# Modulated two-block network with retention, gated recurrence and feed-forward layers

A Trainium2 kernel in Tile, and a series of changes to it. Each change is traced through the code, then its result is given.

The kernel keeps activations and weights as pairs of float32r tiles, a rounded part and its remainder, and `mm3g` forms each product from three matmuls into a PSUM bank. Weights arrive through `wraw` in two `raw` slots, and ACT and DVE split them into two `hi` and two `lo` slots. PE runs in the order of the code, and `filler` slips pieces of the modulation projections between the main matmuls. At the end of a layer, `tail` builds a `Plan` of timed steps for the closing matmuls, norms, transposes and the next layer's first products; the plan's emission order becomes the order on PE, ACT and DVE. Tile supplies the semaphores and releases a slot when all accesses to its tile are done.

## The inputs

The reference program's inputs, by name, type and shape:

~~~text
x: float32 [1, 512, 1024]
c: float32 [1, 1024]
ctx: float32 [1, 256, 1024]
c_ctx: float32 [1024]
ada_w: float32 [2, 1024, 6144]
ada_b: float32 [2, 6144]
norm_g: float32 [2, 4, 1024]
ret_w_in: float32 [1, 1024, 6144]
ret_w_out: float32 [1, 2048, 1024]
ret_decay: float32 [1, 2, 4]
ret_gn: float32 [1, 2048]
hg_w_in: float32 [1, 1024, 5120]
hg_w_out: float32 [1, 1024, 1024]
hg_lb: float32 [2, 1024]
hg_gn: float32 [1, 1024]
m2_w_in: float32 [0, 1024, 5184]
m2_w_out: float32 [0, 2048, 1024]
m2_conv_w: float32 [0, 3, 3072]
m2_conv_b: float32 [0, 3072]
m2_dt_bias: float32 [0, 2, 32]
m2_a_log: float32 [0, 2, 32]
m2_d: float32 [0, 32]
m2_gn: float32 [0, 2048]
ffn_w_up: float32 [2, 1024, 5632]
ffn_conv_w: float32 [2, 3, 2816]
ffn_conv_b: float32 [2, 2816]
ffn_w_down: float32 [2, 2816, 1024]
~~~

## The kernel

This version passes the check below. Parts that the changes do not touch are left out, as marked.

~~~python
from collections import deque
from contextlib import ExitStack
import numpy as np
import concourse.bass as bass
import concourse.tile as tile
from concourse import mybir
F32 = mybir.dt.float32
F32R = mybir.dt.float32r
U8 = mybir.dt.uint8
AF = mybir.ActivationFunctionType
ALU = mybir.AluOpType
P = 128
D = 1024
NF = 8
TL = 512
TC = 256
T = TL + TC
W = 256
EPS = 1e-6
FT = 22
TINY = 1e-37
LAT = slice(0, TL)
CTX = slice(TL, T)
ALL = slice(None)
BOTH = [(0, 0), (256, 0), (512, 1)]
LATENT = BOTH[:2]
class Step:
    def __init__(self, eng, cost, deps, rank, emit, slack):
        self.eng, self.cost, self.deps, self.rank, self.emit, self.slack = eng, cost, deps, rank, emit, slack
        self.end = None
class Plan:
    def __init__(self):
        self.steps = []
    def add(self, eng, cost, deps, rank, emit, slack=0.0):
        self.steps.append(Step(eng, cost, list(deps), rank, emit, slack))
        return self.steps[-1]
    def run(self):
        free = {"PE": 0.0, "ACT": 0.0, "DVE": 0.0, "SP": 0.0}
        left = list(self.steps)
        now = 0.0
        while left:
            ready = lambda s: max([d.end + 0.1 + s.slack for d in s.deps], default=0.0)
            known = [s for s in left if all(d.end is not None for d in s.deps)]
            for eng in free:
                can = [s for s in known if s.eng == eng and ready(s) <= now and free[eng] <= now]
                if can:
                    s = min(can, key=lambda s: s.rank)
                    s.emit()
                    s.end = free[eng] = now + s.cost
                    left.remove(s)
                    known.remove(s)
            known = [s for s in left if all(d.end is not None for d in s.deps)]
            nxt = [max(ready(s), free[s.eng]) for s in known]
            if left:
                now = max(now, min(nxt))
class Net:
    def __init__(self, es, tc, t):
        self.tc, self.nc, self.t = tc, tc.nc, t
        pool = lambda name, **kw: es.enter_context(tc.tile_pool(name=name, bufs=1, **kw))
        self.cp = pool("const")
        self.wp = pool("weights")
        self.up = pool("acts")
        self.dp = pool("scratch", space=bass.MemoryType.DRAM)
        self.pm = pool("psum", space=bass.MemoryType.PSUM)
    def acc(self, name, n=512):
        return self.pm.tile([P, 512], F32, tag="mm", name=name, bufs=6)[:, :n]
    def sml(self, name, n=512):
        return self.pm.tile([P, 512], F32, tag="sc", name=name, bufs=2)[:, :n]
    def const(self, name, dt=F32, pool=None, eng=None):
        ap = self.t[name]
        tl = (pool or self.cp).tile(list(ap.shape), dt, name="c_" + name)
        (eng or self.nc.scalar).dma_start(tl, ap)
        return tl
    def split(self, hi, lo, raw, eng=None):
        self.nc.scalar.activation(hi, raw, AF.Copy)
        (eng or self.nc.vector).tensor_tensor(lo, raw, hi.bitcast(F32), ALU.subtract)
    def wraw(self, srcs, kn, n, name):
        raw = self.wp.tile([P, kn, n], F32, tag="raw", name="r" + name, bufs=2)
        o = 0
        for s in srcs:
            self.nc.sync.dma_start(raw[:, :, o : o + s.shape[2]], s)
            o += s.shape[2]
        return raw
    def weights(self, srcs, kn, n, name, eng=None):
        raw = self.wraw(srcs if isinstance(srcs, list) else [srcs], kn, n, name)
        hi = self.wp.tile([P, kn, n], F32R, tag="hi", name="h" + name, bufs=2)
        lo = self.wp.tile([P, kn, n], F32R, tag="lo", name="l" + name, bufs=2)
        step = 1 if n == 512 else 2
        for k in range(0, kn, step):
            ks = slice(k, k + step)
            self.split(hi[:, ks], lo[:, ks], raw[:, ks], eng)
        return hi, lo
    def mm3g(self, outs, ks):
        nc = self.nc
        n = 3 * len(ks)
        for o, s in outs:
            i = 0
            for lh, ll, rh, rl in ks:
                for a, b in ((lh, rh), (lh, rl), (ll, rh)):
                    nc.tensor.matmul(o, a, b[:, s], start=(i == 0), stop=(i == n - 1))
                    i += 1
                yield 3 * o.shape[1]
    def mm3(self, outs, ks):
        for _ in self.mm3g(outs, ks):
            pass
    def colsum(self, out, parts):
        for j, a in enumerate(parts):
            self.nc.tensor.matmul(out, self.ones, a, start=(j == 0), stop=(j == len(parts) - 1))
    def newton(self, r, ssum):
        self.refine(r[:, 0:1], r[:, 1:2], ssum, D)
    def rstd(self, r, w, ssum, n):
        self.nc.scalar.activation(r, ssum, AF.Abs_reciprocal_sqrt, bias=self.eps, scale=1.0 / n)
        return self.refine(r, w, ssum, n)
    def refine(self, r, w, ssum, n):
        nc = self.nc
        nc.vector.tensor_tensor(w, r, r, ALU.mult)
        nc.vector.scalar_tensor_tensor(w, ssum, n * EPS, w, ALU.add, ALU.mult)
        nc.vector.scalar_tensor_tensor(r, w, -3.0 * n, r, ALU.add, ALU.mult)
        return r
    def setup(self):
# ... lines 121 to 124 left out
        self.ones = cp.tile([P, P], F32, name="ones")
        nc.vector.memset(self.ones, 1.0)
        self.sc = cp.tile([P, NF, 32], F32, name="sc")
# ... lines 128 to 130 left out
        self.mod = [cp.tile([P, 6, NF, 2], F32, name=f"mod{i}") for i in range(2)]
        self.rows = cp.tile([P, 2, 256], F32, name="rows")
        self.eps = cp.tile([P, 1], F32, name="eps")
        nc.vector.memset(self.eps, EPS)
        self.mv = {}
        self.gains = {k: self.dp.tile([2, D], F32, name=f"gain{k[0]}{k[1]}") for k in ((0, 2), (0, 5), (1, 2), (1, 5))}
        self.fill, self.acc_due, self.fin_due = deque(), None, None
    def small_params(self, tmp):
        nc, cp = self.nc, self.cp
        dec = self.const("ret_decay", eng=nc.sync)
        mk = lambda nm: cp.tile([P, 8], F32, name="lg_" + nm)
# ... lines 142 to 167 left out
        mk = lambda nm: cp.tile([P, NF], F32, name="lb_" + nm)
# ... lines 169 to 179 left out
        self.lb = m
    def ada_mm(self, nm, raw, c):
        nc = self.nc
        rows = self.rows[:, c % 2]
# ... lines 184 to 190 left out
    def ada_bias(self, i, s, pt, fs):
        n = fs.stop - fs.start
        self.nc.vector.tensor_tensor(self.mod[i][:, s, fs], pt.rearrange("p (f v) -> p f v", v=2),
                                     self.ada_b[:, i, s, fs].unsqueeze(2).broadcast_to([P, n, 2]), ALU.add)
    def ada_src(self, i, s, c):
        w = self.t["ada_w"][i].rearrange("(k p) n -> p k n", p=P)
        return w[:, :, s * D + c * 256 : s * D + c * 256 + 256]
# ... lines 198 to 211 left out
    def ada(self, i, s, spread=False):
        nc = self.nc
        scr = self.dp.tile([1 if spread else 4, 2, D], F32, name=f"ascr{i}_{s}")
        rows = self.rows
        load = lambda c: self.wraw([self.ada_src(i, s, c)], NF, 256, f"ada{i}_{s}_{c}")
        def part(c):
            rw = self.ada_mm(f"{i}_{s}_{c}", load(c), c)
            for v in range(2):
                nc.scalar.dma_start(scr[:, v, c * 256 : c * 256 + 256], rw[v:P:32, :])
        def weigh(c):
            raw = load(c)
            for v in range(2):
                for k in range(NF):
                    a = self.sc[:, k, v : v + 1]
                    if k == 0:
                        nc.vector.tensor_scalar(rows[:, v], raw[:, k], a, None, ALU.mult)
                    else:
                        nc.vector.scalar_tensor_tensor(rows[:, v], raw[:, k], a, rows[:, v], ALU.mult, ALU.add)
# ... lines 230 to 238 left out
        def finish():
            n = 16 if spread else 64
            g = self.cp.tile([64, P], F32, tag="arow", name=f"arow{i}_{s}")[:n]
# ... lines 242 to 264 left out
    def gain_rows(self, i, s, g, n):
        nc = self.nc
        tab = self.cp.tile([16, 2, P], F32, tag="gtab", name=f"gtab{i}_{s}")
        nc.scalar.dma_start(tab, self.t["gain_tab"][i, s // 5])
        ps = self.sml(f"adag{i}_{s}", P)[0:16]
        nc.tensor.matmul(ps, self.rsel[:n], g, start=True, stop=True)
        nc.vector.tensor_tensor(tab[:, 0], ps, tab[:, 0], ALU.add)
        nc.vector.scalar_tensor_tensor(tab[:, 0], tab[:, 0], -0.5 / D, tab[:, 1], ALU.mult, ALU.mult)
        nc.scalar.dma_start(self.gains[i, s].rearrange("v (f c) -> (v f) c", c=P), tab[:, 0])
    def ada_end(self):
        self.filler(len(self.fill))
        for f in (self.acc_due, self.fin_due):
            if f:
                f()
        self.acc_due = self.fin_due = None
    def filler(self, n):
        for _ in range(n):
            if self.fill:
                self.fill.popleft()()
            elif self.acc_due:
                self.acc_due()
                self.acc_due = None
            elif self.fin_due:
                self.fin_due()
                self.fin_due = None
    def modvec(self, i, which):
# ... lines 291 to 295 left out
        o = self.cp.tile([P, NF, 2], F32, name=f"mv{i}{which}")
# ... lines 297 to 299 left out
    def ubuf(self, shape, dt, name):
        return self.up.tile(shape, dt, tag="u", name=name, bufs=4)
    def new_u(self, name):
        return [self.ubuf([P, 4, T], F32R, f"u{name}{j}") for j in range(4)]
    def uhl(self, u, k, s=ALL):
        return u[k // 4][:, k % 4, s], u[2 + k // 4][:, k % 4, s]
    def norm_in(self, nm, chunk, hsrc, mods, u, big, tmp, late):
# ... lines 307 to 312 left out
        hc, sums = hx[:, :NF], hx[:, NF:]
        nc.sync.dma_start(hc, hsrc.rearrange("(f p) t -> p f t", p=P)[:, :, cs])
        yield "dma"
        for p in range(4):
            q = pair(sums, p // 2) if p % 2 == 0 else tmp(f"qh{p}{nm}").rearrange("p (a t) -> p a t", a=2)
            nc.scalar.activation(q, pair(hc, p), AF.Square)
            if p % 2:
                nc.vector.tensor_tensor(pair(sums, p // 2), pair(sums, p // 2), q, ALU.add)
        yield "sq_h"
        ps = self.sml(f"npsh{nm}", W)
        nc.vector.tensor_tensor(pair(sums, 0), pair(sums, 0), pair(sums, 1), ALU.add)
        self.colsum(ps, [sums[:, j] for j in range(2)])
        r = tmp(f"rh{nm}")
        rb = self.rstd(r[:, :W], r[:, W:], ps, D).unsqueeze(1).broadcast_to([P, 2, W])
        yield "norm_h"
        for p in range(4):
            (nc.gpsimd if p > 1 else nc.vector).tensor_tensor(pair(hc, p), pair(hc, p), rb, ALU.mult)
        yield "unit"
        A = mods()
        for p in range(4):
            uu = [pair(u[j + p // 2][:, :, cs], p % 2) for j in (0, 2)]
            for f in range(2):
                x, a = hc[:, 2 * p + f], A[:, 2 * p + f, v : v + 1]
                nc.scalar.activation(uu[0][:, f], x, AF.Copy, scale=a)
                nc.vector.scalar_tensor_tensor(uu[1][:, f], x, a, uu[0][:, f].bitcast(F32), ALU.mult, ALU.subtract)
            yield f"u{p}"
        for p in range(4):
            self.modulate(pair(hc, p), pair(A, p), pair(late(), p), v)
            self.split(*(pair(u[j + p // 2][:, :, cs], p % 2) for j in (0, 2)), pair(hc, p))
        yield "late"
    def handover(self, nm, y, hsrc, gain, mods, u, hdst, nb, big, tmp):
        nc = self.nc
        per = y[0].shape[1]
        hx = [big([P, 3, D], F32, f"hx{nm}{j}") for j in range((nb + 2) // 3)]
        if nb % 3:
            g = hx[-1][:, 2:3]
        else:
            g = big([P, 3, D], F32, "gr" + nm)[:, 0:2]
        small = lambda n, w: self.cp.tile([P, w], F32, tag=f"sm{w}", name=f"{n}{nm}", bufs=12)
        rows = hsrc.rearrange("(b p) d -> p b d", p=P)
        for j, x in enumerate(hx):
            n = min(3, nb - 3 * j)
            nc.sync.dma_start(x[:, :n], rows[:, 3 * j : 3 * j + n])
        for v in range(g.shape[1]):
            nc.scalar.dma_start(g[:, v], self.gains[gain][v : v + 1].broadcast_to([P, D]))
        yb = lambda b: y[b // per][:, b % per]
        hb = lambda b: hx[b // 3][:, b % 3]
        if u is not None:
            A, B = mods()
        def norms(b, tails):
# ... lines 363 to 366 left out
            def evac(c):
                if not c:
                    ss[0] = small(f"ss{b}", 4)
                nc.vector.tensor_tensor(yb(b)[:, half(c)], tails[c].ps, yb(b)[:, half(c)], ALU.add)
            def square(c):
                nc.scalar.activation(tmp(f"sq{nm}{b}{c}"), yb(b)[:, half(c)], AF.Square, accum_out=ss[0][:, c : c + 1])
            def start(d, x):
                d[0] = small(f"{'rq'[d is q]}{b}", 2)
                nc.scalar.activation(d[0][:, 0:1], x, AF.Abs_reciprocal_sqrt, bias=self.eps, scale=1.0 / D)
            sq = []
            for c in range(2):
                e = add("DVE", 0.67, [tails[c]], (pr, 0), lambda c=c: evac(c))
                tails[c].freed = e
                sq.append(add("ACT", 0.75, [e], (pr, 1), lambda c=c: square(c)))
            n = add("DVE", 0.16, sq, (-1,), lambda: nc.vector.tensor_tensor(ss[0][:, 2:3], ss[0][:, 0:1], ss[0][:, 1:2],
                                                                            ALU.add))
            n = add("ACT", 0.28, [n], (-1,), lambda: start(r, ss[0][:, 2:3]))
            n = add("DVE", 0.55, [n], (-1,), lambda: self.newton(r[0], ss[0][:, 2:3]))
            if u is None:
                for c in range(2):
                    cs = half(c)
                    n = add("DVE", 1.35, [n], (pr, 2), lambda cs=cs: (
                        nc.vector.scalar_tensor_tensor(yb(b)[:, cs], yb(b)[:, cs], r[0][:, 0:1], g[:, v, cs],
                                                       ALU.mult, ALU.mult),
# ... lines 391 to 401 left out
            def diag():
                dg[0] = self.cp.tile([P, P], F32, tag="diag", name=f"dg{nm}{b}", bufs=4)
                nc.vector.tensor_scalar(dg[0], self.ident, q[0][:, 0:1], None, ALU.mult)
            n = add("DVE", 0.25, [n], (-1,), diag)
            return n, dg
        def turn(pr, ready):
            add, v, cs = self.plan.add, int(pr == 2), slice(pr * W, pr * W + W)
            done = []
            for j in range(4):
                ps = {}
                def cross(j=j, ps=ps):
                    ps[0] = self.sml(f"tr{nm}{pr}{j}").rearrange("p (f t) -> p f t", f=2)
                    for f in range(2):
                        for z, (_, dg) in enumerate(ready):
                            k = 2 * j + f
                            nc.tensor.matmul(ps[0][:, f, z * P : z * P + P], hb(2 * pr + z)[:, k * P : k * P + P], dg[0],
                                             start=True, stop=True)
                x = yb(2 * pr + j // 2).rearrange("p (f t) -> p f t", f=4)[:, j % 2 * 2 : j % 2 * 2 + 2]
                hi, lo = (u[z + j // 2][:, j % 2 * 2 : j % 2 * 2 + 2, cs] for z in (0, 2))
                def mod(j=j, ps=ps, x=x):
                    for f in range(2):
                        k = 2 * j + f
                        nc.scalar.activation(x[:, f], ps[0][:, f], AF.Identity, scale=A[:, k, v : v + 1],
                                             bias=B[:, k, v : v + 1])
                prev = self.cross[-2:][:1] if len(self.cross) > 1 else []
                t = add("PE", 0.45, [n for n, _ in ready] + prev, (0,), cross, 1.0)
                m = add("ACT", 0.95, [t], (pr, 4), mod)
                self.cross.append(m)
                e = add("ACT", 0.62, [m], (pr, 5), lambda hi=hi, x=x: nc.scalar.activation(hi, x, AF.Copy))
                done.append(add("DVE", 0.67, [e], (pr, 6), lambda hi=hi, lo=lo, x=x: nc.vector.tensor_tensor(
                    lo, x, hi.bitcast(F32), ALU.subtract)))
            return done
        return norms, turn
    @staticmethod
    def to(g, *labels):
        for label in labels:
            for x in g:
                if x == label:
                    break
    def modulate(self, x, A, B, v):
        for f in range(2):
            self.nc.gpsimd.tensor_scalar(x[:, f], x[:, f], A[:, f, v : v + 1], B[:, f, v : v + 1], ALU.mult, ALU.add)
    def evac(self, y, b, c, ps, first):
        per = y[0].shape[1]
        dst = y[b // per][:, b % per, c * 512 : c * 512 + 512]
        if first:
            self.nc.scalar.activation(dst, ps, AF.Copy)
        else:
            self.nc.vector.tensor_tensor(dst, ps, dst, ALU.add)
    def tail(self, w, x, y, nb, mk, nxt, mid=None):
        self.plan, self.cross = Plan(), []
        add = self.plan.add
        norms, turn = mk(nb)
        def part(step, b, c, kr):
            if step.ps is None:
                step.ps = self.acc(f"tl{self.uid()}")
            for k in kr:
                xh, xl = (z[:, b * P : b * P + P] for z in x(k))
                for z, (l, r) in enumerate(((xh, w[c][0]), (xh, w[c][1]), (xl, w[c][0]))):
                    self.nc.tensor.matmul(step.ps, l, r[:, k], start=(k == 0 and z == 0), stop=(k == 3 and z == 2))
        order = [(b, c) for b in range(nb - 2) for c in range(2)] + [(nb - 2 + b, c) for c in range(2) for b in range(2)]
        n0 = 2 if mid is None else 4
        parts = []
        def begin(st, b, c, kr):
            st.emit = lambda: part(st, b, c, kr)
        for n, (b, c) in enumerate(order):
            st = add("PE", 2.73 if n >= n0 else 2.05, [], (1, n + (n >= n0) * 20), None)
            st.ps = None
            begin(st, b, c, range(4) if n >= n0 else range(3))
            parts.append(st)
        before = [] if mid is None else [add("PE", 0.5, [], (1, 18), lambda: self.filler(mid))]
        last = list(parts)
        for n, (b, c) in enumerate(order[:n0]):
            st = add("PE", 0.68, [parts[n]], (1, 19, n), None)
            def rest(n=n, b=b, c=c):
                part(parts[n], b, c, range(3, 4))
                last[n].ps = parts[n].ps
            st.emit = rest
            last[n] = st
        by = {e: last[n] for n, e in enumerate(order)}
        ready = [norms(b, [by[b, c] for c in range(2)]) for b in range(nb)]
        for n in range(6, len(order)):
            parts[n].deps.append(last[n - 6].freed)
        outs = None
        if nxt:
            outs = self.lead(*nxt[0](), nxt[1](), BOTH if nb == 6 else LATENT,
                             [turn(p, ready[2 * p : 2 * p + 2]) for p in range(nb // 2)],
                             [by[nb - 1, c] for c in range(2)], [p.freed for p in last[-6:]], before)
        with self.tc.manual_schedule(engines={mybir.EngineType.Activation, mybir.EngineType.DVE}):
            self.plan.run()
        return outs and outs()
    def uid(self):
        self.n_uid = getattr(self, "n_uid", 0) + 1
        return self.n_uid
    def lead(self, specs, ctx, u, chunks, us, freed, banks, before):
        add, nc = self.plan.add, self.nc
        wt, need, pl, pc = [], [], [], [None] * 4
        for z, (srcs, name) in enumerate(specs):
            raw, hl = [], []
            got = add("SP", 0.1, before, (0,), lambda raw=raw, srcs=srcs, name=name: raw.append(
                self.wraw(srcs, NF, 256, name)))
            wt.append(hl)
            need.append([])
            for k in range(0, NF, 2):
                ks = slice(k, k + 2)
                def hi(ks=ks, raw=raw, hl=hl, name=name):
                    if not hl:
                        hl.extend(self.wp.tile([P, NF, 256], F32R, tag=t, name=t[0] + name, bufs=2) for t in ("hi", "lo"))
                    nc.scalar.activation(hl[0][:, ks], raw[0][:, ks], AF.Copy)
                e = add("ACT", 0.6, [freed[z], got], (-1 if z == 0 else 1, 9), hi)
                need[z].append(add("DVE", 0.67, [e], (-1 if z == 0 else 1, 9), lambda ks=ks, raw=raw, hl=hl: (
                    nc.vector.tensor_tensor(hl[1][:, ks], raw[0][:, ks], hl[0][:, ks].bitcast(F32), ALU.subtract))))
        def piece(ci, t0, v, j):
            if not pl:
                pl.extend(self.acc(f"ld{self.uid()}") for _ in range(4))
                for z in range(2):
                    if ctx[z]:
                        bank = self.acc(f"ld{self.uid()}")
                        pc[2 * z], pc[2 * z + 1] = bank[:, :TC], bank[:, TC : 2 * TC]
            wh, wl = wt[j // 2]
            ms = slice(j % 2 * P, j % 2 * P + P)
            self.mm3([(pc[j] if v else pl[j][:, t0 : t0 + W], slice(t0, t0 + W))],
                     [(wh[:, k, ms], wl[:, k, ms], *self.uhl(u, k)) for k in range(NF)])
        for ci, (t0, v) in enumerate(chunks):
            for j in range(4):
                if not v or ctx[j // 2]:
                    add("PE", 2.88, us[ci] + need[j // 2] + banks[:4], (2, ci, j), lambda ci=ci, t0=t0, v=v, j=j:
                        piece(ci, t0, v, j), 0.2)
        return lambda: [[(pl[j], LAT)] + ([(pc[j], CTX)] if pc[j] is not None else []) for j in range(4)]
    def lead_in(self, ws, u, hooks):
        pl = [self.acc(f"ld{self.uid()}") for _ in range(4)]
        pc = []
        for z in range(2):
            bank = self.acc(f"ld{self.uid()}")
            pc += [bank[:, :TC], bank[:, TC : 2 * TC]]
        self.lead_ps = pl, pc
        for ci, (t0, v) in enumerate(BOTH):
            for j in range(4):
                wh, wl = ws[j // 2]
# ... lines 541 to 545 left out
    def first(self, u, big, tmp, extra, epi):
# ... lines 547 to 549 left out
        A = [self.ada_now(0, 1, c, big) for c in range(4)]
        B = [self.ada_now(0, 0, c, big) for c in range(4)]
        h = [self.norm_in(f"in{ci}", ch, self.t["hT"], lambda: self.modvec(0, "A1"), u, big, tmp,
                          lambda: self.mod[0][:, 0]) for ci, ch in enumerate(BOTH)]
        def go(*gs):
            for g in gs:
                next(g, None)
        ws = [None, None]
        def lw(z):
            raw = self.wraw([wi[:, :, 1024 * z : 1024 * z + 256]], NF, 256, f"rl{z}")
            hi = self.wp.tile([P, NF, 256], F32R, tag="hi", name=f"hrl{z}", bufs=2)
            lo = self.wp.tile([P, NF, 256], F32R, tag="lo", name=f"lrl{z}", bufs=2)
# ... lines 562 to 595 left out
        wb = [self.cp.tile([P, 2, 2], F32, name=f"wb{z}") for z in range(2)]
# ... lines 597 to 614 left out
        def split_b():
            nc.vector.memset(bx, 0.0)
            nc.vector.tensor_copy(bx[:, :, 0:2], bs)
        def each(ps):
            for j in range(4):
                epi(j, ps[j], wb[j // 2][:, j % 2])
# ... lines 621 to 634 left out
    def retention(self, u, mk, nxt):
# ... lines 636 to 639 left out
        rp = es.enter_context(tc.tile_pool(name="ret", bufs=1))
        big = lambda s, dt, n: rp.tile(s, dt, tag="b", name=n, bufs=7)
        tmp = lambda n, w=TL, dt=F32: rp.tile([P, TL], dt, tag="t", name=n, bufs=7)[:, :w]
        ogd = [self.dp.tile([P, 4, T], F32, name=f"ogd{h}") for h in range(3)]
        def strips(h):
            T1 = rp.tile([P, 896], F32, tag="T1", name=f"T1_{h}")
            T2 = rp.tile([P, 640], F32, tag="T2", name=f"T2_{h}")
            gf, ngb = self.ret_lg[:, h : h + 1], self.ret_nlg[:, 4 + h : 5 + h]
            def piece(dst, base, g, mask):
                w = dst.shape[1]
                nc.gpsimd.iota(dst, [[1, w]], base=base, channel_multiplier=-1, allow_small_or_imprecise_dtypes=True)
                nc.scalar.activation(dst, dst, AF.Exp, scale=g)
                if mask:
                    nc.gpsimd.affine_select(dst, dst, [[mask, w]], ALU.is_ge, 0.0, base=mask * base,
                                            channel_multiplier=-mask)
# ... lines 655 to 696 left out
        def qk(h):
            X = [big([P, 2, 2, T], F32R, f"qk{which}_{h}") for which in range(2)]
            def epi(which, j, pl, pc):
                rot(X, h, which, j, pl)
                flat(X, h, which, j, pc)
# ... lines 702 to 705 left out
        def vproj(h):
# ... lines 707 to 710 left out
            def mm(ps, s, c):
                ss = slice(s * P, s * P + P)
                for k in range(4):
                    uh, ul = self.uhl(u, 4 * c + k, ss)
                    wh, wl = ws[c][0][:, k], ws[c][1][:, k]
                    for z, (a, b) in enumerate(((uh, wh), (uh, wl), (ul, wh))):
                        nc.tensor.matmul(ps, a, b, start=(c == 0 and k == 0 and z == 0),
                                         stop=(c == 1 and k == 3 and z == 2))
            def tok(s, ps=None):
# ... lines 720 to 724 left out
                sm = rp.tile([P, 2], F32, tag="vs", name=f"vs{h}_{s}", bufs=2)
# ... lines 726 to 738 left out
        def attend(h, q, k, v, T1, T2):
            on = big([P, 4, T], F32, f"on{h}")
            seq = [(LAT, TL, s, s == 0, s == 5) for s in range(6)] + [(CTX, TC, s, s == 4, s == 5) for s in (4, 5)]
            av = {}
            def score(ts, width, s, first, last):
                ps = self.sml(f"s{h}_{width}_{s}", width)
                ss = slice(s * P, s * P + P)
# ... lines 746 to 755 left out
                return ph, pl
            def value(ts, width, s, first, last, ph, pl):
                if first:
                    av[width] = [self.acc(f"av{h}_{width}_{d}", width) for d in range(4)]
                for d in range(4):
                    ds = slice(d * P, d * P + P)
                    for z, (a, b) in enumerate(((v[0], ph), (v[0], pl), (v[1], ph))):
                        nc.tensor.matmul(av[width][d], a[:, s, ds], b, start=(first and z == 0),
                                         stop=(last and z == 2))
                if last:
                    for d in range(4):
                        if d % 2:
                            nc.vector.tensor_copy(on[:, d, ts], av[width][d])
                        else:
                            nc.scalar.activation(on[:, d, ts], av[width][d], AF.Copy)
            pend = [(*seq[0], *score(*seq[0]))]
            for n, e in enumerate(seq[1:]):
                pend.append((*e, *score(*e)))
                if n == 0:
                    v[2]()
                if n == 2:
                    self.filler(1)
                value(*pend.pop(0))
            value(*pend.pop(0))
            def squares(ts, width):
                sq = [tmp(f"sq{h}{width}{d}", width) for d in range(4)]
                for d in range(4):
                    nc.scalar.activation(sq[d], on[:, d, ts], AF.Square)
                    if d % 2:
                        nc.vector.tensor_tensor(sq[d - 1], sq[d - 1], sq[d], ALU.add)
                nc.vector.tensor_tensor(sq[0], sq[0], sq[2], ALU.add)
                return sq[0]
            def scaled(ts, width, sq):
                ps = self.sml(f"rn{h}{width}", width)
                self.colsum(ps, [sq])
                r = self.rstd(tmp(f"rret{h}{width}", width), tmp(f"wret{h}{width}", width), ps, 512)
                for d in range(4):
                    nc.gpsimd.tensor_tensor(on[:, d, ts], on[:, d, ts], r, ALU.mult)
            for e in ((LAT, TL), (CTX, TC)):
                mids.append(lambda e=e, sq=squares(*e): scaled(*e, sq))
            return on
        def gate(h, on):
            og = [big([P, 4, T], F32R, f"og{j}_{h}") for j in range(2)] if h == 3 else None
            late = []
            def epi(m, pl, pc):
                sgs = []
                for z, (ps, s) in enumerate(((pl, LAT), (pc, CTX))):
                    sg = tmp(f"sg{h}{m}{z}", s.stop - s.start)
                    nc.scalar.activation(sg, ps, AF.Silu)
                    sgs.append((sg, s))
                def rest():
                    for sg, s in sgs:
                        nc.vector.scalar_tensor_tensor(on[:, m, s], sg, self.ret_gn[:, h * 4 + m : h * 4 + m + 1],
                                                       on[:, m, s], ALU.mult, ALU.mult)
                    if og:
                        self.split(og[0][:, m], og[1][:, m], on[:, m])
                if mids:
                    late.append(rest)
                    return
                for f in late:
                    f()
                late.clear()
                rest()
            proj(4096 + h * 512, 512, f"g{h}_", epi)
            if h < 3:
                nc.gpsimd.dma_start(ogd[h], on)
            return og
        with tc.manual_schedule(engines={mybir.EngineType.SP}):
            self.setup()
            rope = []
            def extra():
                rope.extend(self.const(c, pool=rp, eng=nc.sync) for c in ("rope_row", "rope_col"))
                self.small_params(tmp)
                X0.extend(big([P, 2, 2, T], F32R, f"qk{which}_0") for which in range(2))
            def part(j, ps, wb):
                (rot if ps.shape[1] == TL else flat)(X0, 0, j // 2, j % 2, ps, wb)
            X0 = []
            self.first(u, big, tmp, extra, part)
# ... lines 834 to 876 left out
    def ffn_lead(self, i):
        wu = self.t["ffn_w_up"][i].rearrange("(k p) n -> p k n", p=P)
        return [([wu[:, :, c : c + 256]], f"fl{i}{c}") for c in (0, FT * P)], (i == 0, i == 0)
    def ffn(self, i, outs0, u, nb, mk, nxt):
# ... lines 881 to 887 left out
        fp = es.enter_context(self.tc.tile_pool(name=f"ffn{i}", bufs=1))
        cw, cb = self.const("conv_w", pool=fp), self.const("conv_b", pool=fp)
        big = lambda s, dt, n: fp.tile(s, dt, tag="b", name=n, bufs=7)
        banks = lambda: [(self.acc(f"f{self.uid()}", s.stop - s.start), s) for s in toks]
        def conv(mt, pa):
            c = fp.tile([P, T], F32, tag="c", name=f"c{i}{mt}", bufs=4)
            w = lambda j: cw[:, i, j, mt : mt + 1]
            for ps, s in pa:
                nc.scalar.activation(c[:, s], ps, AF.Identity, bias=cb[:, i, mt : mt + 1], scale=w(1))
                L = 64 if s is LAT else TC
# ... lines 898 to 904 left out
            return c
        def gated(c, pv, hi, lo):
            for ps, s in pv:
                nc.vector.tensor_tensor(c[:, s], ps, c[:, s], ALU.mult)
            self.split(hi, lo, c[:, :width])
        tmp = lambda n: fp.tile([P, T], F32, tag="c", name=n, bufs=4)[:, :TL]
        sizes = (6, 6, 6, 4)
        gts, y = [], []
        def gview(k, part):
            gt = gts[part]
            if k >= 4 and len(gt) == 2:
                gt.append(big([P, 4, T], F32R, f"gt{i}{part}2"))
            v = lambda hl: (gt[hl][:, k] if k < 4 else gt[2][:, hl * 2 + k - 4])[:, :width]
            return v(0), v(1)
# ... lines 919 to 964 left out
    def hgrn_lead(self):
        return [(self.hgrn_src(0, *jk), f"hl{jk[0]}") for jk in ((1, 2), (0, 4))], (True, False)
    def hgrn_src(self, h, *cols):
        wi = self.t["hg_w_in"].rearrange("(k p) n -> p k n", p=P)
        return [wi[:, :, 1024 * j + P * h : 1024 * j + P * h + P] for j in cols]
    def hgrn(self, outs0, u, mk, nxt):
# ... lines 971 to 974 left out
        hp = es.enter_context(tc.tile_pool(name="hgrn", bufs=1))
        ies = ExitStack()
        ip = ies.enter_context(tc.tile_pool(name="heads", bufs=1))
        tl = lambda shape, tag, name, bufs: ip.tile(shape, F32, tag=tag, name=name, bufs=bufs)
        tmp = lambda n, w=TL: hp.tile([P, TL], F32, tag="t", name=n, bufs=8)[:, :w]
        mf = tl([P, 7, P], "L", "mf", 3)
        nc.scalar.dma_start(mf, t["masks"])
        masks = hp.tile([P, 7, P], U8, name="masks")
        nc.vector.tensor_copy(masks, mf)
        ident = self.ident
        half = lambda n: hp.tile([P, 4, TL], F32, tag="og", name=n, bufs=2)
# ... lines 986 to 999 left out
        def project(h, z, outs=None, between=()):
            AK = hp.tile([P, 2, 2, T], F32, tag="AK", name=f"AK{h}", bufs=2)
            A, K = AK[:, 0], AK[:, 1]
# ... lines 1003 to 1033 left out
        def attend(h, z):
# ... lines 1035 to 1038 left out
            Q = tl([P, 2, TL], "Q", f"Q{h}", 2)
# ... lines 1040 to 1051 left out
            for n in range(4):
                for b in range(2):
                    rows = slice(64 * b, 64 * b + 64)
                    nc.tensor.matmul(ck(ps, n)[rows, rows], ck(k0, n)[:, rows], ck(q, n)[:, rows],
                                     start=True, stop=True, tile_position=(0, 64 * b))
            DG = tl([P, 4, P], "DG", f"DG{h}", 1)
            for b in range(2):
                rows = slice(64 * b, 64 * b + 64)
                nc.vector.tensor_tensor(DG[rows, :, rows], n4(ps)[rows, :, rows],
                                        ident[rows, rows].unsqueeze(1).broadcast_to([64, 4, 64]), ALU.mult)
            for li in range(7):
                hh = 1 << li
                vw = lambda x: x.rearrange("p (n l) -> p n l", l=2 * hh)
                hf = (slice(0, hh), slice(hh, 2 * hh))
                L = tl([P, 2, TL], "L", f"L{h}{li}", 3)
                for d in range(2):
                    nc.scalar.activation(vw(L[:, 0])[:, :, hf[d]], vw(K[:, d, LAT])[:, :, hf[d]], AF.Copy)
                    nc.gpsimd.tensor_scalar(vw(L[:, 1])[:, :, hf[1 - d]], vw(Q[:, d])[:, :, hf[1 - d]], 1.0, 0.0,
                                            ALU.mult, ALU.add)
                tt = tots[li].rearrange("p d (n l) -> p d n l", l=2)
                for X, d, hd in ((K, 0, 0), (K, 1, 1), (Q, 0, 1), (Q, 1, 0)):
                    nb = X.shape[2] // (2 * hh)
                    xv = vw(X[:, d])[:, :, hf[hd]]
                    nc.vector.tensor_tensor(xv, xv, tt[:, d, :nb, 1 - hd : 2 - hd].broadcast_to([P, nb, hh]), ALU.mult)
                yield 3
                ps = self.sml(f"hl{h}{li}")
                x = int(li == 6)
                for n in range(4):
                    for b in range(2):
                        rows, cols = (slice(64 * z, 64 * z + 64) for z in (b, b ^ x))
                        nc.tensor.matmul(ck(ps, n)[rows, cols], ck(L[:, 0], n)[:, rows], ck(L[:, 1], n)[:, cols],
                                         start=True, stop=True, tile_position=(0, 64 * b))
                for b in range(2):
                    rows, cols = (slice(64 * z, 64 * z + 64) for z in (b, b ^ x))
                    nc.vector.copy_predicated(DG[rows, :, cols],
                                              masks[rows, li, cols].unsqueeze(1).broadcast_to([64, 4, 64]),
                                              n4(ps)[rows, :, cols])
            tot = tots[7]
            order = ((4, 5, 0, 1, 2, 3), (5, 4, 3, 2, 1, 0))
            KT = tl([P, 2, 5, P], "KT", f"KT{h}", 1)
            S = tl([P, 2, 4, P], "S", f"S{h}", 1)
            for d in range(2):
                for j0, j1 in ((0, 4), (4, 5)):
                    yield 1
                    ps = self.sml(f"ht{h}{d}{j0}")
                    for j in range(j0, j1):
                        nc.tensor.transpose(ck(ps, j - j0), ck(K[:, d], order[d][j]), ident)
                    nc.scalar.activation(KT[:, d, j0:j1], n4(ps)[:, : j1 - j0], AF.Copy)
            for d in range(2):
                st = tl([P, P], "s0", f"s0{h}{d}", 2)
                for j0, j1 in ((0, 4), (4, 5)):
                    yield 1
                    ps = self.sml(f"hc{h}{d}{j0}")
                    for j in range(j0, j1):
                        nc.tensor.matmul(ck(ps, j - j0), KT[:, d, j], v(order[d][j]), start=True, stop=True)
                    for j in range(j0, j1):
                        c = ck(ps, j - j0)
                        dst = st if j == 0 else S[:, d, j - 1]
                        if j == 0:
                            nc.vector.tensor_copy(dst, c)
                        else:
                            n = order[d][j]
                            nc.vector.scalar_tensor_tensor(dst, st, tot[:, d, n : n + 1], c, ALU.mult, ALU.add)
                        st = dst
            yield 1
            o = self.acc(f"ho{h}")
            for n in range(4):
                nc.tensor.matmul(ck(o, n), v(n), DG[:, n], start=True, stop=False)
                nc.tensor.matmul(ck(o, n), S[:, 0, n], ck(Q[:, 0], n), start=False, stop=False)
                nc.tensor.matmul(ck(o, n), S[:, 1, 3 - n], ck(Q[:, 1], n), start=False, stop=True)
            sq = tmp(f"hsq{h}")
            nc.scalar.activation(sq, o, AF.Square)
            yield 2
            ps = self.sml(f"hn{h}")
            self.colsum(ps, [sq])
            r = self.rstd(tmp(f"rhg{h}"), tmp(f"whg{h}"), ps, P)
            nc.vector.tensor_tensor(r, o, r, ALU.mult)
            nc.vector.scalar_tensor_tensor(og[h // 4][:, h % 4], g, self.hg_gn[:, h : h + 1], r, ALU.mult, ALU.mult)
        def spl(h):
            self.split(gh[h // 4][:, h % 4], gh[2 + h // 4][:, h % 4], og[h // 4][:, h % 4])
        def out1():
            gh.extend(self.ubuf([P, 4, TL], F32R, f"hgs{j}") for j in range(4))
            for h in range(4):
                spl(h)
            y.append(hp.tile([P, 2, D], F32, tag="og", name="yh0", bufs=2))
            y.append(hp.tile([P, 2, D], F32, tag="AK", name="yh1", bufs=2))
            for c in range(2):
                wh, wl = self.weights(wo[:, 0:4, c * 512 : c * 512 + 512], 4, 512, f"hwo{c}")
                for m in range(4):
                    ps = self.acc(f"hwo{c}{m}")
                    ms = slice(m * P, m * P + P)
                    yield from self.mm3g([(ps, ALL)], [(gh[0][:, k, ms], gh[2][:, k, ms], wh[:, k], wl[:, k]) for k in range(4)])
                    self.evac(y, m, c, ps, True)
                    if m == 2:
                        self.filler(1)
                        yield 4096
            for h in range(4, 7):
                spl(h)
        def weave(main, quota, weight, fill):
            used, acc = 0, 0
            for w in main:
                acc += w
                while used < quota * acc / weight:
                    d = next(fill, None)
                    if d is None:
                        break
                    used += d
            for _ in fill:
                pass
        def chain(*gs):
            for x in gs:
                yield from x
        z = {}
        for _ in chain(project(0, z, outs0), vpart(0, range(3))):
# ... lines 1166 to 1181 left out
        pp = es.enter_context(tc.tile_pool(name="hpost", bufs=1))
        big = lambda s, dt, n: pp.tile(s, dt, tag="pb", name=n, bufs=2)
# ... lines 1184 to 1186 left out
    def run(self):
        with self.tc.manual_schedule(engines={mybir.EngineType.PE}):
            self.body()
    def body(self):
        t = self.t
        self.h = self.dp.tile([T, D], F32, name="h_dram")
        def joint(nm, gain, nxt, hsrc, hdst):
            st = []
            def u():
                if not st:
                    st.extend(self.new_u(nm))
                return st
            def mk(nb, y, big, tmp):
                mods = lambda: (self.modvec(nxt[0], nxt[1]), self.mod[nxt[0]][:, nxt[2]])
                return self.handover(nm, y, hsrc, gain, mods, None if nxt is None else u(), hdst, nb, big, tmp)
            return u, mk
# ... lines 1203 to 1215 left out
def tables():
    inv = (np.float32(10000.0) ** (-np.arange(64, dtype=np.float32) / np.float32(64))).astype(np.float32)
    sgn = np.where(np.arange(P) < 64, 1.0, -1.0)[:, None]
    def tab(n):
        ang = (inv[np.arange(P) % 64][:, None] * np.arange(n, dtype=np.float32)[None]).astype(np.float32)
        cs = np.stack([np.cos(ang.astype(np.float64)), np.sin(ang.astype(np.float64)) * sgn], 1)
        return np.stack([cs, cs / 16], 1).astype(np.float32)
# ... lines 1223 to 1231 left out
    return {"rsel": np.tile(np.eye(16, dtype=np.float32), (4, 1)), "rope_row": tab(8), "rope_col": tab(64), "masks": masks, "sel": sel.reshape(64, 16),
            "fold": np.tile(np.eye(32, 2, dtype=np.float32), (4, 1)),
# ... lines 1234 to 1263 left out
def build(tc, t):
    with ExitStack() as es:
        Net(es, tc, t).run()
def kernel(**inputs):
# ... lines 1268 to 1271 left out
    t = {n: nc.dram_tensor(n, v.shape, mybir.dt.from_np(v.dtype), kind="ExternalInput").ap()
         for n, v in arrays.items()}
    t["out"] = nc.dram_tensor("out", (TL, D), F32, kind="ExternalOutput").ap()
# ... lines 1275 to 1279 left out
~~~

## The check

Each version is built for the chip and then run in the instruction-level simulator with its race detector on. The run must end, and the outputs must be finite and agree with the reference within bounds. A version can fail by a data race (a PSUM bank conflict among them), a semaphore race, a deadlock, NaN or inf, wrong values, a read of memory that it has not written, or a refusal by the build. The simulator fills memory that was never written with NaN and refuses most reads of bytes that still belong to an earlier tile. Tile gives a tile its slot at its first write; tiles of one tag take their slots in the order in which the code first writes them, while other ready work may be reordered; a deadlock over slots is found when the kernel is built.

## Change 1, to the kernel above

This one passes the check and is taken as given; a later change starts from it.

~~~diff
--- before.py
+++ after.py
@@ -348,7 +348,7 @@
             g = hx[-1][:, 2:3]
         else:
             g = big([P, 3, D], F32, "gr" + nm)[:, 0:2]
-        small = lambda n, w: self.cp.tile([P, w], F32, tag=f"sm{w}", name=f"{n}{nm}", bufs=12)
+        small = lambda n, w: self.cp.tile([P, w], F32, tag=f"sm{w}", name=f"{n}{nm}", bufs=6)
         rows = hsrc.rearrange("(b p) d -> p b d", p=P)
         for j, x in enumerate(hx):
             n = min(3, nb - 3 * j)
@@ -791,8 +791,14 @@
                 r = self.rstd(tmp(f"rret{h}{width}", width), tmp(f"wret{h}{width}", width), ps, 512)
                 for d in range(4):
                     nc.gpsimd.tensor_tensor(on[:, d, ts], on[:, d, ts], r, ALU.mult)
-            for e in ((LAT, TL), (CTX, TC)):
-                mids.append(lambda e=e, sq=squares(*e): scaled(*e, sq))
+            held = []
+            def step(i):
+                if i:
+                    scaled(*held.pop())
+                if i < 2:
+                    e = ((LAT, TL), (CTX, TC))[i]
+                    held.append((*e, squares(*e)))
+            mids.extend(lambda i=i: step(i) for i in range(3))
             return on
         def gate(h, on):
             og = [big([P, 4, T], F32R, f"og{j}_{h}") for j in range(2)] if h == 3 else None
~~~

## Change 2, to the kernel above

~~~diff
--- before.py
+++ after.py
@@ -1090,35 +1090,34 @@
             order = ((4, 5, 0, 1, 2, 3), (5, 4, 3, 2, 1, 0))
             KT = tl([P, 2, 5, P], "KT", f"KT{h}", 1)
             S = tl([P, 2, 4, P], "S", f"S{h}", 1)
-            for d in range(2):
-                for j0, j1 in ((0, 4), (4, 5)):
-                    yield 1
-                    ps = self.sml(f"ht{h}{d}{j0}")
-                    for j in range(j0, j1):
-                        nc.tensor.transpose(ck(ps, j - j0), ck(K[:, d], order[d][j]), ident)
-                    nc.scalar.activation(KT[:, d, j0:j1], n4(ps)[:, : j1 - j0], AF.Copy)
-            for d in range(2):
-                st = tl([P, P], "s0", f"s0{h}{d}", 2)
-                for j0, j1 in ((0, 4), (4, 5)):
-                    yield 1
-                    ps = self.sml(f"hc{h}{d}{j0}")
-                    for j in range(j0, j1):
-                        nc.tensor.matmul(ck(ps, j - j0), KT[:, d, j], v(order[d][j]), start=True, stop=True)
-                    for j in range(j0, j1):
-                        c = ck(ps, j - j0)
-                        dst = st if j == 0 else S[:, d, j - 1]
-                        if j == 0:
-                            nc.vector.tensor_copy(dst, c)
-                        else:
-                            n = order[d][j]
-                            nc.vector.scalar_tensor_tensor(dst, st, tot[:, d, n : n + 1], c, ALU.mult, ALU.add)
-                        st = dst
+            trips = [[(d, j) for j in range(4)] for d in range(2)] + [[(0, 4), (1, 4)]]
+            for i, trip in enumerate(trips):
+                yield 1 + (i == 2)
+                ps = self.sml(f"ht{h}{i}")
+                for z, (d, j) in enumerate(trip):
+                    nc.tensor.transpose(ck(ps, z), ck(K[:, d], order[d][j]), ident)
+                nc.scalar.activation(KT[:, i, 0:4] if i < 2 else KT[:, :, 4], n4(ps)[:, : len(trip)], AF.Copy)
+            st = [tl([P, P], "s0", f"s0{h}{d}", 2) for d in range(2)]
+            for i, trip in enumerate(trips):
+                yield 1 + (i == 2)
+                ps = self.sml(f"hc{h}{i}")
+                for z, (d, j) in enumerate(trip):
+                    nc.tensor.matmul(ck(ps, z), KT[:, d, j], v(order[d][j]), start=True, stop=True)
+                for z, (d, j) in enumerate(trip):
+                    c = ck(ps, z)
+                    dst = st[d] if j == 0 else S[:, d, j - 1]
+                    if j == 0:
+                        nc.vector.tensor_copy(dst, c)
+                    else:
+                        n = order[d][j]
+                        nc.vector.scalar_tensor_tensor(dst, st[d], tot[:, d, n : n + 1], c, ALU.mult, ALU.add)
+                    st[d] = dst
             yield 1
             o = self.acc(f"ho{h}")
-            for n in range(4):
+            for n in (1, 2, 3, 0):
                 nc.tensor.matmul(ck(o, n), v(n), DG[:, n], start=True, stop=False)
-                nc.tensor.matmul(ck(o, n), S[:, 0, n], ck(Q[:, 0], n), start=False, stop=False)
-                nc.tensor.matmul(ck(o, n), S[:, 1, 3 - n], ck(Q[:, 1], n), start=False, stop=True)
+                nc.tensor.matmul(ck(o, n), S[:, 1, 3 - n], ck(Q[:, 1], n), start=False, stop=False)
+                nc.tensor.matmul(ck(o, n), S[:, 0, n], ck(Q[:, 0], n), start=False, stop=True)
             sq = tmp(f"hsq{h}")
             nc.scalar.activation(sq, o, AF.Square)
             yield 2
~~~

The change groups the `hgrn` transposes and state products into three trips, the last serving both directions, and reorders the matmuls that accumulate into `o`. Two things are to be checked: whether `KT[:, :, 4]` and each `st[d]` chain receive their own direction's blocks in order, with both `s0` tiles live, and whether each column group of `o` starts and stops around all of its three products.

The third trip is `[(0, 4), (1, 4)]`, so chunk `z` of its bank belongs to direction `z`, and `KT[:, :, 4]` takes two chunks in that order. Trips 0 and 1 fill `KT[:, i, 0:4]`, and 4 + 4 + 2 covers the ten blocks once. In the products, j = 0 copies into direction `d`'s `s0` tile. Then j = 1 to 3 carry `st[d]` through `S[:, d, 0]` to `S[:, d, 2]`, and j = 4 reads `S[:, d, 2]` and writes `S[:, d, 3]`. A head has two `s0` tiles for two slots, each last read at its own j = 1. The chains are separate and in order.

The loop over `(1, 2, 3, 0)` visits each n once, with three consecutive matmuls: `DG` with `start=True`, direction 1, then direction 0 with `stop=True`. The Trainium skill's PSUM page says a group's first matmul clears written-bits of the whole bank and leaves the data. At each start no other group is half summed, and a finished group receives no further matmul, so all four sums stay complete.

Verdict: it passes the check.

Result: the version passed the check.

## Change 3, on top of change 1

~~~diff
--- before.py
+++ after.py
@@ -35,7 +35,7 @@
         self.steps.append(Step(eng, cost, list(deps), rank, emit, slack))
         return self.steps[-1]
     def run(self):
-        free = {"PE": 0.0, "ACT": 0.0, "DVE": 0.0, "SP": 0.0}
+        free = {"PE": 0.0, "ACT": 0.0, "DVE": 0.0}
         left = list(self.steps)
         now = 0.0
         while left:
@@ -469,7 +469,8 @@
             st.ps = None
             begin(st, b, c, range(4) if n >= n0 else range(3))
             parts.append(st)
-        before = [] if mid is None else [add("PE", 0.5, [], (1, 18), lambda: self.filler(mid))]
+        if mid is not None:
+            add("PE", 0.5, [], (1, 18), lambda: self.filler(mid))
         last = list(parts)
         for n, (b, c) in enumerate(order[:n0]):
             st = add("PE", 0.68, [parts[n]], (1, 19, n), None)
@@ -486,20 +487,19 @@
         if nxt:
             outs = self.lead(*nxt[0](), nxt[1](), BOTH if nb == 6 else LATENT,
                              [turn(p, ready[2 * p : 2 * p + 2]) for p in range(nb // 2)],
-                             [by[nb - 1, c] for c in range(2)], [p.freed for p in last[-6:]], before)
+                             [by[nb - 1, c] for c in range(2)], [p.freed for p in last[-6:]])
         with self.tc.manual_schedule(engines={mybir.EngineType.Activation, mybir.EngineType.DVE}):
             self.plan.run()
         return outs and outs()
     def uid(self):
         self.n_uid = getattr(self, "n_uid", 0) + 1
         return self.n_uid
-    def lead(self, specs, ctx, u, chunks, us, freed, banks, before):
+    def lead(self, specs, ctx, u, chunks, us, freed, banks):
         add, nc = self.plan.add, self.nc
         wt, need, pl, pc = [], [], [], [None] * 4
         for z, (srcs, name) in enumerate(specs):
-            raw, hl = [], []
-            got = add("SP", 0.1, before, (0,), lambda raw=raw, srcs=srcs, name=name: raw.append(
-                self.wraw(srcs, NF, 256, name)))
+            raw = self.wraw(srcs, NF, 256, name)
+            hl = []
             wt.append(hl)
             need.append([])
             for k in range(0, NF, 2):
@@ -507,10 +507,10 @@
                 def hi(ks=ks, raw=raw, hl=hl, name=name):
                     if not hl:
                         hl.extend(self.wp.tile([P, NF, 256], F32R, tag=t, name=t[0] + name, bufs=2) for t in ("hi", "lo"))
-                    nc.scalar.activation(hl[0][:, ks], raw[0][:, ks], AF.Copy)
-                e = add("ACT", 0.6, [freed[z], got], (-1 if z == 0 else 1, 9), hi)
+                    nc.scalar.activation(hl[0][:, ks], raw[:, ks], AF.Copy)
+                e = add("ACT", 0.6, [freed[z]], (-1 if z == 0 else 1, 9), hi)
                 need[z].append(add("DVE", 0.67, [e], (-1 if z == 0 else 1, 9), lambda ks=ks, raw=raw, hl=hl: (
-                    nc.vector.tensor_tensor(hl[1][:, ks], raw[0][:, ks], hl[0][:, ks].bitcast(F32), ALU.subtract))))
+                    nc.vector.tensor_tensor(hl[1][:, ks], raw[:, ks], hl[0][:, ks].bitcast(F32), ALU.subtract))))
         def piece(ci, t0, v, j):
             if not pl:
                 pl.extend(self.acc(f"ld{self.uid()}") for _ in range(4))
~~~

The change removes the SP steps from `Plan`, so `lead` issues its two `wraw` loads while the plan is built, ahead of `self.filler(mid)`. Two things are to be checked: whether any `raw` slot the filler needs can be released without PE work ordered after the filler, and whether the `hi` and `lo` splits read `raw` tiles that keep their slots until the last split.

Tag `raw` has `bufs=2`. `lead` runs while `tail` still builds the plan, and its two specs call `self.wraw(srcs, NF, 256, name)` there, so both slots hold lead tiles before `self.plan.run()` emits anything. With `mid` set, PE's order is four parts, the filler at `(1, 18)`, then the `rest` steps at `(1, 19, n)`. The filler's `ada` entries use `load(c)`, another `raw` tile, with zero slots free.

A lead tile's release needs its four `hi` copies on ACT. They follow `freed[z]`, planned to end no earlier than 11.51, while the first `square` is emitted at 10.25. `tail` runs the plan under `manual_schedule` for ACT and DVE, which keeps the emission order, so the copies stand behind that `square`. It needs the first `evac`, which needs the first `rest`. `rest` stands behind the filler's `ada_mm` work on PE; a `weigh` entry would block DVE ahead of `evac` instead. Either needs the missing tile, and the circle closes.

The splits do keep their tiles: `raw[:, ks]` is read until the fourth pair, and that hold is what the filler waits on.

Verdict: it deadlocks.

Result: the version deadlocked.

~~~text
DeadlockException: Deadlock detected!
Tile rada1_5_2_15416 (needed by I-15417, InstDMACopy from kernel.py::81) is waiting for a slot of tag 'raw' of pool 'weights' (bufs=2); all of that tag's slots are held by rfl10_15370, rfl12816_15372.
If the tiles on a line above must be live at the same time, raise bufs= for their tag or give some of them another tag.
  line 1281, in kernel: with tile.TileContext(nc, schedule_with_timeline_sim=True) as tc:
~~~

## Change 4, to the kernel above

~~~diff
--- before.py
+++ after.py
@@ -35,7 +35,7 @@
         self.steps.append(Step(eng, cost, list(deps), rank, emit, slack))
         return self.steps[-1]
     def run(self):
-        free = {"PE": 0.0, "ACT": 0.0, "DVE": 0.0, "SP": 0.0}
+        free = {"PE": 0.0, "ACT": 0.0, "DVE": 0.0}
         left = list(self.steps)
         now = 0.0
         while left:
@@ -348,7 +348,7 @@
             g = hx[-1][:, 2:3]
         else:
             g = big([P, 3, D], F32, "gr" + nm)[:, 0:2]
-        small = lambda n, w: self.cp.tile([P, w], F32, tag=f"sm{w}", name=f"{n}{nm}", bufs=12)
+        small = lambda n, w: self.cp.tile([P, w], F32, tag=f"sm{w}", name=f"{n}{nm}", bufs=6)
         rows = hsrc.rearrange("(b p) d -> p b d", p=P)
         for j, x in enumerate(hx):
             n = min(3, nb - 3 * j)
@@ -486,20 +486,19 @@
         if nxt:
             outs = self.lead(*nxt[0](), nxt[1](), BOTH if nb == 6 else LATENT,
                              [turn(p, ready[2 * p : 2 * p + 2]) for p in range(nb // 2)],
-                             [by[nb - 1, c] for c in range(2)], [p.freed for p in last[-6:]], before)
+                             [by[nb - 1, c] for c in range(2)], [p.freed for p in last[-6:]])
         with self.tc.manual_schedule(engines={mybir.EngineType.Activation, mybir.EngineType.DVE}):
             self.plan.run()
         return outs and outs()
     def uid(self):
         self.n_uid = getattr(self, "n_uid", 0) + 1
         return self.n_uid
-    def lead(self, specs, ctx, u, chunks, us, freed, banks, before):
+    def lead(self, specs, ctx, u, chunks, us, freed, banks):
         add, nc = self.plan.add, self.nc
         wt, need, pl, pc = [], [], [], [None] * 4
         for z, (srcs, name) in enumerate(specs):
-            raw, hl = [], []
-            got = add("SP", 0.1, before, (0,), lambda raw=raw, srcs=srcs, name=name: raw.append(
-                self.wraw(srcs, NF, 256, name)))
+            raw = self.wraw(srcs, NF, 256, name)
+            hl = []
             wt.append(hl)
             need.append([])
             for k in range(0, NF, 2):
@@ -507,10 +506,10 @@
                 def hi(ks=ks, raw=raw, hl=hl, name=name):
                     if not hl:
                         hl.extend(self.wp.tile([P, NF, 256], F32R, tag=t, name=t[0] + name, bufs=2) for t in ("hi", "lo"))
-                    nc.scalar.activation(hl[0][:, ks], raw[0][:, ks], AF.Copy)
-                e = add("ACT", 0.6, [freed[z], got], (-1 if z == 0 else 1, 9), hi)
+                    nc.scalar.activation(hl[0][:, ks], raw[:, ks], AF.Copy)
+                e = add("ACT", 0.6, [freed[z]], (-1 if z == 0 else 1, 9), hi)
                 need[z].append(add("DVE", 0.67, [e], (-1 if z == 0 else 1, 9), lambda ks=ks, raw=raw, hl=hl: (
-                    nc.vector.tensor_tensor(hl[1][:, ks], raw[0][:, ks], hl[0][:, ks].bitcast(F32), ALU.subtract))))
+                    nc.vector.tensor_tensor(hl[1][:, ks], raw[:, ks], hl[0][:, ks].bitcast(F32), ALU.subtract))))
         def piece(ci, t0, v, j):
             if not pl:
                 pl.extend(self.acc(f"ld{self.uid()}") for _ in range(4))
~~~

The change has `lead` issue its `wraw` loads while the plan is built instead of in SP steps after `before`, and cuts `small` from twelve buffers to six. Two things are to be checked: whether six `sm2` slots serve the `r` and `q` tiles in planned order, and whether `self.filler(mid)` can get its `raw` slots without waiting on PE work ordered after it.

Each `sm2` tile is first written by `start` on ACT. Block 0's `start` follows the sum of two `square` results, and each `square` follows an `evac` of a finished PE part. With `mid` set, the first four parts stop at k = 2, and their `rest` steps at `(1, 19, n)` come after the filler at `(1, 18)`. In that tail no `sm2` slot is requested until the filler's work has passed, so the six slots do not decide.

`before` still adds the filler step, but nothing depends on it. `lead` calls `self.wraw` twice while the plan is built, and these tiles take both slots of tag `raw`. The filler's `ada` entry then asks `load(c)` for a third.

A slot opens only after a lead tile's four `hi` copies and four `lo` subtractions. The copies wait for `freed[z]` in the plan and sit behind block 0's first `square` on ACT. That needs `evac`, and `evac` needs `rest`. `rest` sits behind `ada_mm` on PE, or `evac` behind `weigh` on DVE, and either reads the tile that has no slot. Nothing in this circle can move.

Verdict: it deadlocks.

Result: the version deadlocked.

~~~text
DeadlockException: Deadlock detected!
Tile rada1_5_2_15416 (needed by I-15417, InstDMACopy from kernel.py::81) is waiting for a slot of tag 'raw' of pool 'weights' (bufs=2); all of that tag's slots are held by rfl10_15370, rfl12816_15372.
If the tiles on a line above must be live at the same time, raise bufs= for their tag or give some of them another tag.
  line 1274, in kernel: with tile.TileContext(nc, schedule_with_timeline_sim=True) as tc:
~~~
